# A change to a kernel

A Trainium2 kernel in Tile. Each change is traced through the code before it is run; then its result is given, and at the end why.

## The inputs

From the reference program:

~~~python
D_MODEL = 2048
BATCH = 1
SEQ = 512
DEPTH = 1
HEAD_DIM = 128
FOX_HEADS = 8
RET_HEADS = 8
FOX_WIDTH = FOX_HEADS * HEAD_DIM
RET_WIDTH = RET_HEADS * HEAD_DIM
N_BRANCH = 2
Q_BLOCK = 128
RET_CHUNK = 128
N_GROUPS = 4
EXPERTS_PER_GROUP = 8
N_EXPERTS = N_GROUPS * EXPERTS_PER_GROUP
TOP_K = 2
D_EXPERT = 512
EXPERT_BLOCK = 128
ROPE_BASE = 10000.0
EPS = 1e-6
IN_WIDTH = 3 * FOX_WIDTH + FOX_HEADS + 4 * RET_WIDTH + N_BRANCH * D_MODEL
kernel_name = 'fox_retnet_hier_moe_block'
_drawn_inputs = setup_inputs
def setup_inputs(seed: int = 0) -> dict:
    key = jax.random.key(seed)
    ks = jax.random.split(key, 20)
    f32 = jnp.float32
    nrm = lambda k, shape, scale: jax.random.normal(k, shape, f32) * scale
    x = jax.random.normal(ks[0], (BATCH, SEQ, D_MODEL), f32)
    offsets = jax.random.randint(ks[1], (BATCH, 1), 0, 1024, dtype=jnp.int32)
    positions = offsets + jnp.arange(SEQ, dtype=jnp.int32)[None, :]
    return {
        'x': x,
        'positions': positions,
        'norm_mix_w': 1.0 + nrm(ks[2], (DEPTH, D_MODEL), 0.02),
        'w_in': nrm(ks[3], (DEPTH, D_MODEL, IN_WIDTH), D_MODEL ** -0.5),
        'fox_b_f': 2.0 + nrm(ks[4], (DEPTH, FOX_HEADS), 0.1),
        'ret_gn_w': 1.0 + nrm(ks[5], (DEPTH, RET_WIDTH), 0.02),
        'w_branch': nrm(ks[6], (DEPTH, N_BRANCH, FOX_WIDTH, D_MODEL), FOX_WIDTH ** -0.5),
        'b_gate': nrm(ks[7], (DEPTH, N_BRANCH, D_MODEL), 0.01),
        'w_out': nrm(ks[8], (DEPTH, D_MODEL, D_MODEL), D_MODEL ** -0.5),
        'norm_ffn_w': 1.0 + nrm(ks[9], (DEPTH, D_MODEL), 0.02),
        'w_router_group': nrm(ks[10], (DEPTH, D_MODEL, N_GROUPS), D_MODEL ** -0.5),
        'b_router_group': nrm(ks[11], (DEPTH, N_GROUPS), 0.01),
        'w_router_expert': nrm(ks[12], (DEPTH, D_MODEL, N_EXPERTS), D_MODEL ** -0.5),
        'b_router_expert': nrm(ks[13], (DEPTH, N_EXPERTS), 0.01),
        'w1': nrm(ks[14], (DEPTH, N_EXPERTS, D_MODEL, D_EXPERT), D_MODEL ** -0.5),
        'w3': nrm(ks[15], (DEPTH, N_EXPERTS, D_MODEL, D_EXPERT), D_MODEL ** -0.5),
        'w2': nrm(ks[16], (DEPTH, N_EXPERTS, D_EXPERT, D_MODEL), D_EXPERT ** -0.5),
        'norm_final_w': 1.0 + nrm(ks[17], (D_MODEL,), 0.02),
    }
def setup_inputs(seed=0):
    import zlib
    import numpy as np
    out = dict(_drawn_inputs(seed))
    spreads = {}
    factors = {'ret_gn_w': 4.189,
     'b_gate': 8.0,
     'b_router_group': 22.255,
     'b_router_expert': 4.861,
     'norm_final_w': 7.997,
     'fox_b_f': 3.283,
     'norm_ffn_w': 3.441}
    for name, (base, spread) in spreads.items():
        noise = np.random.default_rng([zlib.crc32(name.encode()), seed]).standard_normal(out[name].shape)
        drawn = base * np.exp(spread * noise) if base else spread * noise
        out[name] = jnp.asarray(drawn.astype(out[name].dtype))
    for name, factor in factors.items():
        out[name] = (out[name] * factor).astype(out[name].dtype)
    return out
~~~

## The kernel

This version passes the check below. Parts that the changes do not touch are left out, as marked.

~~~python
# ... lines 1 to 3 stand in the diff
import concourse.tile as tile
from concourse import mybir
from concourse.bass import ds, IndirectOffsetOnAxis
from concourse.masks import make_identity
from concourse._compat import with_exitstack
F32 = mybir.dt.float32
F32R = mybir.dt.float32r
BF = mybir.dt.bfloat16
I32 = mybir.dt.int32
AF = mybir.ActivationFunctionType
OP = mybir.AluOpType
AX = mybir.AxisListType
PSUM = bass.MemoryType.PSUM
DRAM = bass.MemoryType.DRAM
P = 128
D = 2048
T = 512
NT = T // P
KT = D // P
H = 8
NG = 4
EPG = 8
NE = 32
DE = 512
SLOTS = 64
# ... lines 29 to 32 left out
def units_a():
# ... lines 34 to 42 left out
    for j in range(KT):
        u += [("g0", j, 0), ("g1", j, 0)]
    u += [("br", j, 0) for j in range(KT)]
# ... lines 46 to 48 left out
class Stream:
    def __init__(self, tc, raw, split):
        self.tc, self.nc, self.raw, self.split = tc, tc.nc, raw, split
        self.src, self.cur, self.half = None, None, 2
    def first(self, src):
        self.cur, self.half = self.raw.tile([P, 2, 2048], F32, name="wraw"), 0
        self.src = src
    def unit(self, src_of=None, after=None, whole=False):
        nc = self.nc
        if self.half == 2:
            self.cur, self.half = self.raw.tile([P, 2, 2048], F32, name="wraw"), 0
            nc.sync.dma_start(self.cur, src_of())
        w = self.cur[:, self.half, :]
# ... lines 62 to 69 stand in the diff
                nc.scalar.copy(hi, w)
                nc.vector.tensor_sub(lo, w, hi.bitcast(F32))
            self.half += 1
            return hi, lo
        if self.src is not None:
            n = 512 if self.half == 0 else 2048
        for q in range(2048 // n):
            c = slice(q * n, (q + 1) * n)
            if self.src is not None:
                nc.sync.dma_start(w[:, c], self.src[:, self.half, c])
                if n < 2048:
                    self.fill(q)
            nc.scalar.copy(hi[:, c], w[:, c])
            nc.vector.tensor_sub(lo[:, c], w[:, c], hi[:, c].bitcast(F32))
        self.half += 1
        if self.half == 2:
            self.src = None
        return hi, lo
def bcast_rows(src, off, n):
    return bass.AP(tensor=src.tensor, offset=src.offset + off, ap=[[0, P], [1, n]])
def rsqrt(nc, pool, v, n):
# ... lines 91 to 93 left out
    nc.vector.tensor_scalar(w.bitcast(I32), t.bitcast(I32), -1.0, float(0x5F3759DF),
                            op0=OP.mult, op1=OP.add)
    for _ in range(3):
        if n == 1:
            nc.vector.scalar_tensor_tensor(t, w, v, w, op0=OP.mult, op1=OP.mult)
# ... lines 99 to 101 left out
        nc.vector.tensor_scalar(t, t, -0.5, 1.5, op0=OP.mult, op1=OP.add)
# ... lines 103 to 105 left out
def hybrid_block(ctx, tc, a, out):
    nc = tc.nc
    order = units_a()
    pool = lambda name, bufs=1, **k: tc.tile_pool(name=name, bufs=bufs, **k)
    hold = lambda name, bufs=1, **k: ctx.enter_context(pool(name, bufs, **k))
    def b3(ap, *shape):
        return ap.to_broadcast([P] + list(shape))
    ctx.enter_context(tc.manual_schedule(engines={mybir.EngineType.SP}))
# ... lines 114 to 116 left out
    raw = hold("raw", 2)
    split = hold("split", 2)
    stream = Stream(tc, raw, split)
    pos = [0]
    def unit(kind, i, g=0, after=None):
        assert order[pos[0]] == (kind, i, g), (order[pos[0]], kind, i, g)
        k = pos[0]
        pos[0] += 1
        if k == 0:
            stream.first(a["wA"][0].rearrange("p (u n) -> p u n", u=2))
        return stream.unit(lambda: a["wA"][k // 2].rearrange("p (u n) -> p u n", u=2), after)
    nmw = consts.tile([P, KT], F32, name="nmw")
    nc.sync.dma_start(nmw, a["norm_mix_w"])
    ident = consts.tile([P, P], F32, name="ident")
    make_identity(nc, ident)
    nfw = consts.tile([P, KT], F32, name="nfw")
    nc.gpsimd.dma_start(nfw, a["norm_ffn_w"])
    NR = NG + NE
    gates_d = [[dram.tile([P, T], F32, name=f"gate{n}_{j}") for j in range(KT)] for n in range(2)]
    c_d = dram.tile([H, T], F32, name="c_d")
    ybuf = dram.tile([2 * T, D], F32, name="ybuf")
    scL = ExitStack()
    xin = scL.enter_context(pool("xload", 3, side="right"))
    scO = ExitStack()
    vp = scO.enter_context(pool("v", 8, reuse_waits="tile"))
    scX = ExitStack()
    xp = scX.enter_context(pool("xn", 1))
    xh = xp.tile([P, KT, T], F32R, name="xh")
    xl = xp.tile([P, KT, T], F32R, name="xl")
    scP = ExitStack()
    pj = scP.enter_context(pool("pj", 4, space=PSUM))
    psS = scP.enter_context(pool("psS", 2, space=PSUM))
    psT = scP.enter_context(pool("psT", 2, space=PSUM))
    scT = ExitStack()
    ca = scT.enter_context(pool("ca", 1, reuse_waits="tile"))
    at = scT.enter_context(pool("at", 2, reuse_waits="tile"))
    def work(name, shape=(P, T), dtype=F32):
        return at.tile(list(shape), dtype, name=name, tag="work", bufs=6)
# ... lines 155 to 157 left out
    def load_x(g, part=None):
# ... lines 159 to 161 left out
        parts = range(4) if part is None else (part,)
        nc.sync.dma_start(xt[:, parts[0]:parts[-1] + 1], a["xT"][:, 4 * g + parts[0]:4 * g + parts[-1] + 1])
        for kk in parts:
            k = 4 * g + kk
            nc.scalar.activation(xh[:, k], xt[:, kk], AF.Copy, scale=nmw[:, k:k + 1])
            nc.vector.scalar_tensor_tensor(xl[:, k], xt[:, kk], nmw[:, k:k + 1], xh[:, k].bitcast(F32),
                                           op0=OP.mult, op1=OP.subtract)
    stream.fill = lambda q: load_x(0, q)
    def inv_rms():
        ss = small.tile([P, NT], F32, name="ss4")
        for t in range(NT):
            xt = xin.tile([P, D], F32, name="xt")
            nc.sync.dma_start(xt, a["x"][t * P:(t + 1) * P])
            nc.scalar.activation(xt, xt, AF.Square, accum_out=ss[:, t:t + 1])
        nc.vector.tensor_scalar(ss, ss, 1.0 / D, EPS, op0=OP.mult, op1=OP.add)
        nc.vector.tensor_copy(rcol, rsqrt(nc, small, ss, NT))
        rr = psT.tile([P, NT, P], F32, name="pt")
        for t in range(NT):
            nc.tensor.matmul(rr[:, t], rcol[:, t:t + 1].to_broadcast([P, P]), ident, start=True, stop=True)
        nc.scalar.copy(rrow, rr.rearrange("p a b -> p (a b)"))
    def proj_T(kind, i):
        hi, lo = unit(kind, i)
        acc = pj.tile([P, T], F32, name="acc")
        for k in range(KT):
            wh, wl = hi[:, k * P:(k + 1) * P], lo[:, k * P:(k + 1) * P]
            nc.tensor.matmul(acc, wh, xh[:, k], start=(k == 0), stop=False)
            nc.tensor.matmul(acc, wh, xl[:, k], start=False, stop=False)
            nc.tensor.matmul(acc, wl, xh[:, k], start=False, stop=(k == KT - 1))
        return acc
    def proj_V(kind, q):
        v = [vp.tile([P, T], F32, name="v") for _ in range(NT)]
        accs = [pj.tile([P, T], F32, name="acc") for _ in range(NT)]
        for g in range(4):
            if kind == "fv" and q == 0 and g:
                load_x(g)
            hi, lo = unit(kind, q, g)
            for t in range(NT):
                for kk in range(4):
                    k = 4 * g + kk
                    s = slice(t * P, (t + 1) * P)
                    wh, wl = hi[:, kk * T:(kk + 1) * T], lo[:, kk * T:(kk + 1) * T]
                    nc.tensor.matmul(accs[t], xh[:, k, s], wh, start=(k == 0), stop=False)
                    nc.tensor.matmul(accs[t], xh[:, k, s], wl, start=False, stop=False)
                    nc.tensor.matmul(accs[t], xl[:, k, s], wh, start=False, stop=(k == KT - 1))
        if kind == "fv" and q == 0:
            inv_rms()
        for t in range(NT):
            nc.scalar.activation(v[t], accs[t], AF.Copy, scale=rcol[:, t:t + 1])
# ... lines 210 to 212 left out
    def decay():
        wf = xin.tile([P, KT, H], F32, name="wf", bufs=1)
        nc.gpsimd.dma_start(wf, a["w_f"])
        wfs = xin.tile([P, KT, 40], F32R, name="wfs", bufs=1)
        zz = work("zz", (P, KT, 24))
# ... lines 218 to 221 left out
        acc = pj.tile([P, T], F32, name="acc")
        for k in range(KT):
            nc.tensor.matmul(acc[:40], wfs[:, k], xh[:, k], start=(k == 0), stop=False)
            nc.tensor.matmul(acc[:40], wfs[:, k], xl[:, k], start=False, stop=(k == KT - 1))
# ... lines 226 to 231 left out
        nc.scalar.copy(e, acc[32:40])
        nc.vector.tensor_add(z, acc[0:H], e)
        nc.vector.tensor_mul(z, z, rrow[0:H])
        nc.vector.tensor_scalar_add(z, z, bf)
        nc.vector.scalar_tensor_tensor(e, z, -1.0, z, op0=OP.mult, op1=OP.max)
        nc.scalar.activation(e, e, AF.Exp, scale=-1.0)
# ... lines 238 to 240 left out
        nc.vector.tensor_tensor_scan(c, e, m, 0.0, op0=OP.mult, op1=OP.add)
        nc.gpsimd.dma_start(c_d, c)
        pt = psT.tile([P, 4, P], F32, name="pt")
        for t in range(NT):
            nc.tensor.transpose(pt[:, t, :H], c[:, t * P:(t + 1) * P], ident[:H, :H])
        nc.vector.tensor_copy(cq, pt[:, :, :H])
    zero = at.tile([P, P], F32, name="zero", bufs=1)
    nc.gpsimd.memset(zero, 0.0)
    def fox_head(h, v):
        acc = proj_T("fq", h)
        qT = at.tile([P, T], F32, name="qT")
        nc.vector.scalar_tensor_tensor(qT, acc, 1.0 / math.sqrt(P), rrow, op0=OP.mult, op1=OP.mult)
        acc = proj_T("fk", h)
        kT = at.tile([P, T], F32, name="kT")
        nc.vector.tensor_mul(kT, acc, rrow)
        ck = at.tile([P, T], F32, name="ck", bufs=1)
        nc.gpsimd.dma_start(ck, bcast_rows(c_d, h * T, T))
        po = psT.tile([P, 4, P], F32, name="pt")
        hs = slice((h % 4) * P, (h % 4 + 1) * P)
        for t in range(NT):
            n = (t + 1) * P
            ts_ = slice(t * P, n)
# ... lines 263 to 265 left out
            nc.vector.scalar_tensor_tensor(s[:, :n], S[:, :n], cq[:, t, h:h + 1], ck[:, :n],
                                           op0=OP.add, op1=OP.subtract)
# ... lines 268 to 275 left out
            rs = small.tile([P, 1], F32, name="rs")
            nc.vector.reciprocal(rs, sm)
            nc.vector.tensor_scalar_mul(s[:, :n], s[:, :n], rs)
            pp = psS.tile([P, T], F32, name="S")
            for j in range(t + 1):
                nc.tensor.transpose(pp[:, j * P:(j + 1) * P], s[:, j * P:(j + 1) * P], ident)
# ... lines 282 to 286 left out
        done = nc.scalar.copy(oT[h], po.rearrange("p a b -> p (a b)"))
        with tc.issue_after(done.ins):
            nc.scalar.dma_start(ybuf[h * P:(h + 1) * P].rearrange("p (a b) -> p a b", b=P),
                                zero[:, None, :].to_broadcast([P, D // P, P]))
    def rope_tables():
# ... lines 292 to 296 left out
        kk = work("kk")
# ... lines 298 to 301 left out
        nc.vector.tensor_scalar(kk, ang, 1.0 / (2 * math.pi), 12582912.0, op0=OP.mult, op1=OP.add)
        nc.vector.tensor_scalar(kk, kk, 12582912.0, None, op0=OP.subtract)
        c1, c2 = 6.28125, 2029.0 / 2 ** 20
        for c in (c1, c2, 2 * math.pi - c1 - c2):
            nc.vector.scalar_tensor_tensor(ang, kk, -c, ang, op0=OP.mult, op1=OP.add)
# ... lines 307 to 309 left out
        nc.vector.scalar_tensor_tensor(kk, ang, -1.0, ang, op0=OP.mult, op1=OP.max)
        nc.vector.tensor_scalar(kk, kk, -1.0, math.pi / 2, op0=OP.mult, op1=OP.add)
        nc.scalar.activation(cos, kk, AF.Sin)
# ... lines 313 to 315 left out
    def rotate(acc, cos, sin, name):
        sw = work("sw")
        nc.scalar.copy(sw[0:64], acc[64:128])
        nc.scalar.copy(sw[64:128], acc[0:64])
        r = at.tile([P, T], F32, name=name)
        nc.vector.tensor_mul(r, acc, cos)
# ... lines 322 to 324 left out
    def ret_head(h, v, cos, sin, gnw):
        qr = rotate(proj_T("rq", h), cos, sin, "qT")
        kr = rotate(proj_T("rk", h), cos, sin, "kT")
        acc = proj_T("rg", h)
        rg = work("rg")
        sg = work("sg")
        nc.vector.tensor_mul(rg, acc, rrow)
        nc.scalar.activation(sg, rg, AF.Sigmoid)
        nc.vector.tensor_mul(rg, rg, sg)
# ... lines 334 to 349 left out
        st = small.tile([P, NT, 6], F32, name="st")
        mv = small.tile([P, NT, 2], F32, name="mv")
        for t in range(NT):
            nc.vector.bn_stats(st[:, t], po[:, t])
            nc.vector.bn_aggr(mv[:, t], st[:, t])
        ve = small.tile([P, NT], F32, name="ve")
        nc.vector.tensor_scalar(ve, mv[:, :, 1], EPS, None, op0=OP.add)
        r = rsqrt(nc, small, ve, NT)
        on = work("on", (P, NT, P))
        for t in range(NT):
            nc.vector.tensor_scalar(on[:, t], po[:, t], mv[:, t, 0:1], r[:, t:t + 1],
                                    op0=OP.subtract, op1=OP.mult)
        pp = psS.tile([P, T], F32, name="S")
        for t in range(NT):
            nc.tensor.transpose(pp[:, t * P:(t + 1) * P], on[:, t], ident)
        nc.vector.scalar_tensor_tensor(oT[H + h], pp, gnw[:, h:h + 1], rg, op0=OP.mult, op1=OP.mult)
# ... lines 366 to 368 left out
    o_pool = scA.enter_context(pool("oT", 1, side="right", reuse_waits="tile"))
# ... lines 370 to 382 left out
    bg = ca.tile([P, 2, KT], F32, name="bg")
    nc.gpsimd.dma_start(bg, a["b_gate"])
    for j in range(KT):
        for n in range(2):
            acc = proj_T(f"g{n}", j)
            g = work("gs")
            nc.vector.tensor_mul(g, acc, rrow)
# ... lines 390 to 392 left out
    def split_o(pl, tag, i):
        oh.append(pl.tile([P, T], F32R, name=f"oh{i}", tag=tag))
        ol.append(pl.tile([P, T], F32R, name=f"ol{i}", tag=tag))
        hi = nc.scalar.copy(oh[i], oT[i])
        lo = nc.vector.tensor_sub(ol[i], oT[i], oh[i].bitcast(F32))
        return lo.ins, hi.ins
# ... lines 399 to 402 left out
    os_pool = scO.enter_context(pool("os", 2 * (2 * H - NT), reuse_waits="tile"))
    done = []
    for i in range(NT, 2 * H):
        done.append(split_o(os_pool, "os", i))
    scA.close()
    scM = ExitStack()
    mp = scM.enter_context(pool("mT", 1, side="right", reuse_waits="tile"))
    mh = [mp.tile([P, T], F32R, name=f"mh{j}") for j in range(KT)]
    ml = [mp.tile([P, T], F32R, name=f"ml{j}") for j in range(KT)]
    with pool("mtmp", 2, reuse_waits="tile") as mt:
        for j in range(KT):
            hi, lo = unit("br", j, after=done[3] if j == 1 else None)
            gs, bs = [], []
            for n in range(2):
                g = mt.tile([P, T], F32, name=f"g{n}")
                nc.gpsimd.dma_start(g, gates_d[n][j])
                gs.append(g)
                b = pj.tile([P, T], F32, name="acc")
                for k in range(H):
                    i = n * H + k
                    wh, wl = hi[:, i * P:(i + 1) * P], lo[:, i * P:(i + 1) * P]
# ... lines 424 to 426 left out
                bs.append(b)
            nc.vector.tensor_mul(gs[0], bs[0], gs[0])
            nc.vector.tensor_mul(gs[1], bs[1], gs[1])
            nc.vector.tensor_add(gs[0], gs[0], gs[1])
            nc.scalar.copy(mh[j], gs[0])
            nc.vector.tensor_sub(ml[j], gs[0], mh[j].bitcast(F32))
    scO.close()
    hp = hold("h3", 1, reuse_waits="tile")
    h3 = [hp.tile([P, NT, D], BF, name=f"h3_{i}") for i in range(3)]
    rp = [hold("route", 1, reuse_waits="tile")]
# ... lines 437 to 441 left out
    slot1 = rp[0].tile([P, 2, SLOTS], F32, name="slot1")
    nc.gpsimd.iota(slot1, pattern=[[0, 2], [1, SLOTS]], base=1, channel_multiplier=0,
# ... lines 444 to 461 left out
    nc.vector.tensor_add(sum100, ident[:, :NR], ident[:, 64:64 + NR])
    def f(name, *shape):
        return rp[0].tile([P] + list(shape), F32, name=name)
    with pool("wr", 1, reuse_waits="tile") as wrp, pool("ht", 2, reuse_waits="tile") as ht:
        wr = wrp.tile([P, KT, NR], F32, name="wr")
        nc.gpsimd.dma_start(wr, a["w_router"])
        nc.vector.tensor_mul(wr, wr, b3(nfw[:, :, None], KT, NR))
        wrs = wrp.tile([P, KT, 100], F32R, name="wrs")
        zr = ht.tile([P, KT, 28], F32, name="zr", tag="l1", bufs=1)
# ... lines 471 to 475 left out
        lgs = ht.tile([P, T], F32, name="l1", bufs=1)
        for c in range(4):
            cs = slice(c * T, (c + 1) * T)
            accs = [pj.tile([P, T], F32, name="acc") for _ in range(NT)]
            hc = ht.tile([P, NT, T], F32, name="hc", bufs=1)
            nc.gpsimd.dma_start(hc, a["x"].rearrange("(t p) d -> p t d", p=P)[:, :, cs])
            def residual(t):
                nc.vector.tensor_add(hc[:, t], accs[t], hc[:, t])
            def squares(t):
                sq = ht.tile([P, T], BF, name="sq", bufs=1)
                nc.scalar.activation(sq, hc[:, t], AF.Square, accum_out=ssh[:, t, c:c + 1])
            def turned(blocks):
                pt = psS.tile([P, T], F32, name="S")
                for n, (k, t) in enumerate(blocks):
                    nc.tensor.transpose(pt[:, n * P:(n + 1) * P], hc[:, t, k * P:(k + 1) * P], ident)
                hh = ht.tile([P, T], F32R, name="hh")
                hl = ht.tile([P, T], F32R, name="hl")
                nc.scalar.copy(hh, pt)
                nc.vector.tensor_sub(hl, pt, hh.bitcast(F32))
                return hh, hl
            def logits(d, p, hh, hl):
                nc.tensor.matmul(lg[p][:100], wrs[:, d], hh, start=(d == 0), stop=False)
                nc.tensor.matmul(lg[p][:100], wrs[:, d], hl, start=False, stop=(d == KT - 1))
            def halves(a, i):
                return (x[:, 2 * i * P:(2 * i + 2) * P] for x in a)
            def pair_logits(p, parts):
                for n, hhl in enumerate(parts):
                    for i in range(2):
                        logits(4 * c + 2 * n + i, p, *halves(hhl, i))
                i = nc.scalar.copy(lgs[:100, 2 * p * P:(2 * p + 2) * P], lg[p][:100])
# ... lines 506 to 511 left out
            def split_h(t):
                nc.scalar.copy(h3[0][:, t, cs], hc[:, t])
                nc.gpsimd.tensor_sub(hc[:, t], hc[:, t], h3[0][:, t, cs])
                nc.scalar.copy(h3[1][:, t, cs], hc[:, t])
                nc.gpsimd.tensor_sub(h3[2][:, t, cs], hc[:, t], h3[1][:, t, cs])
            last = c == 3
            for g in range(4):
                hi, lo = unit("wo", c, g)
                for t in range(NT):
                    if last and g == 3 and t == 3:
                        residual(0), residual(1)
                        p01 = pair(0)
                    for kk in range(4):
                        k = 4 * g + kk
                        s = slice(t * P, (t + 1) * P)
                        wh, wl = hi[:, kk * T:(kk + 1) * T], lo[:, kk * T:(kk + 1) * T]
                        nc.tensor.matmul(accs[t], mh[k][:, s], wh, start=(k == 0), stop=False)
                        nc.tensor.matmul(accs[t], mh[k][:, s], wl, start=False, stop=False)
                        nc.tensor.matmul(accs[t], ml[k][:, s], wh, start=False, stop=(k == KT - 1))
            if last:
# ... lines 532 to 535 left out
                logits_out = pair_logits(1, p23)
                for t in range(NT):
                    squares(t)
            else:
# ... lines 540 to 542 left out
                for k in range(4):
                    hhl = turned([(k, t) for t in range(NT)])
                    for p in range(2):
                        logits(4 * c + k, p, *halves(hhl, p))
# ... lines 547 to 550 left out
        nc.vector.tensor_scalar(vh, vh, 1.0 / D, EPS, op0=OP.mult, op1=OP.add)
        rh = rsqrt(nc, rp[0], vh, NT)
        nc.vector.tensor_mul(L, pv, b3(rh[:, :, None], NT, NR))
        nc.vector.tensor_add(L, L, b3(br[:, None, :], NT, NR))
    scM.close()
    scP.close()
    scC = ExitStack()
    rp[0] = scC.enter_context(pool("route2", 1, reuse_waits="tile"))
    idb = rp[0].tile([P, P], BF, name="idb")
    nc.gpsimd.tensor_copy(idb, ident)
    fold = rp[0].tile([P, P], F32, name="fold")
    half = P // 2
    nc.vector.tensor_add(fold[:, :half], ident[:, :half], ident[:, half:])
    nc.vector.tensor_add(fold[:, half:], ident[:, :half], ident[:, half:])
    iota32 = rp[0].tile([P, NE], F32, name="iota32")
    nc.gpsimd.iota(iota32, pattern=[[1, NE]], base=0, channel_multiplier=0,
                   allow_small_or_imprecise_dtypes=True)
    def first_max(src, *n):
# ... lines 569 to 571 left out
        tags.append(x)
        m, s, m2, oh = f(x + "m", *n[:-1]), scr.get(n) or f(x + "s", *n), f(x + "n", *n[:-1]), f(x + "o", *n)
        scr[n] = s
        rv = rev[:, :n[-1]]
        for _ in n[:-1]:
            rv = rv.unsqueeze(1)
        nc.vector.reduce_max(m, src, axis=AX.X)
        nc.vector.tensor_tensor(s, src, spread(m), op=OP.is_equal)
# ... lines 580 to 584 left out
    LE = L[:, :, NG:].rearrange("p t (g j) -> p t g j", g=NG)
    LE2 = f("LE2", NT, NG, EPG)
    _, oh1 = first_max(LE, NT, NG, EPG)
    gm, ohg = first_max(L[:, :, :NG], NT, NG)
    nc.vector.scalar_tensor_tensor(LE2, oh1, NEG, LE, op0=OP.mult, op1=OP.add)
    _, oh2 = first_max(LE2, NT, NG, EPG)
    A1 = f("A1", NT, NG, EPG)
    A = rp[0].tile([P, NT, NE], BF, name="A")
    A2 = aux[:, :, 8:40]
    ohg_b = b3(ohg[:, :, :, None], NT, NG, EPG)
# ... lines 595 to 597 left out
    psA = scC.enter_context(pool("psA", 2, space=PSUM))
    psG = scC.enter_context(pool("psG", 2, space=PSUM))
    psR = scC.enter_context(pool("psR", 2, space=PSUM))
    psY = scC.enter_context(pool("psY", 2, space=PSUM))
    rk = psY.tile([P, NT, NE], F32, name="rk", tag="y")
    for t in range(NT):
        for u in range(t):
            nc.tensor.matmul(rk[:, t], ones, A[:, u], start=(u == 0), stop=False)
        nc.tensor.matmul(rk[:, t], upper, A[:, t], start=(t == 0), stop=True)
    rank1 = f("rank1", NT, NE)
    nc.vector.scalar_tensor_tensor(rank1, rk, 1.0, A, op0=OP.add, op1=OP.mult)
    def split3(dst, src):
        r = f("s3", NT)
        nc.vector.tensor_copy(dst[:, :, 0], src)
        nc.vector.tensor_sub(r, src, dst[:, :, 0])
        nc.vector.tensor_copy(dst[:, :, 1], r)
        nc.vector.tensor_sub(dst[:, :, 2], r, dst[:, :, 1])
    split3(aux, rh)
    fwk = rp[0].tile([KT, P], F32, name="fwk")
# ... lines 617 to 624 stand in the diff
        for t in range(NT):
            i = eng.tensor_scalar(S[:, t], slot1.rearrange("p a b -> p (a b)"), rsel[:, t:t + 1], None,
                                  op0=OP.is_equal)
        gathering.append(i.ins)
        ax = psY.tile([P, 40], F32, name="ax", tag="y")
        for t in range(NT):
# ... lines 631 to 637 stand in the diff
            for d in range(8):
                for t in range(NT):
                    for i in range(3):
# ... lines 641 to 650 stand in the diff
                nc.tensor.matmul(ws, S[:, t], auxw[:, t], start=(t == 0), stop=(t == NT - 1))
            wsl = cp.tile([P, 1], F32, name="wsl", bufs=1)
            nc.vector.reduce_sum(wsl, ws, axis=AX.X)
            sp = psR.tile([P, NT, P], F32, name="tr")
            for t in range(NT):
                nc.tensor.matmul(sp[:, t], S[:, t], idb, start=True, stop=True)
            sT = cp.tile([P, NT, P], F32R, name="sT", bufs=1)
            nc.scalar.copy(sT, sp)
            return xs, rs, (wsl, sT)
        ix = cp.tile([P, 1], F32, name="ix", bufs=3)
        idx = cp.tile([P, 1], I32, name="idx", bufs=3)
# ... lines 662 to 753 stand in the diff
        cnt = psY.tile([P, NE], F32, name="cnt", tag="y")
        for t in range(NT):
            nc.tensor.matmul(cnt, ones, A[:, t], start=(t == 0), stop=(t == NT - 1))
        nb, gt, en = f("nb", NE), f("gt", NE), f("en", NE)
        nc.vector.tensor_scalar(nb, cnt, float(SLOTS), None, op0=OP.is_gt)
        for i in range(2, T // SLOTS):
            nc.vector.tensor_scalar(gt, cnt, float(i * SLOTS), None, op0=OP.is_gt)
            nc.vector.tensor_add(nb, nb, gt)
        nc.vector.memset(gt, 1.0)
        nc.vector.tensor_tensor_scan(en, gt, nb, 0.0, op0=OP.mult, op1=OP.add)
        sta, it = f("sta", NE), f("it", 1)
        nc.vector.tensor_sub(sta, en, nb)
        nc.vector.memset(it, 0.0)
        nblk = rp[0].tile([P, 1], I32, name="nblk")
        nc.vector.tensor_copy(nblk, en[:, NE - 1:NE])
# ... lines 769 to 775 stand in the diff
                j = 4 * g + k
                nc.tensor.matmul(b[:, k], ident[:KT, j:j + 1].to_broadcast([KT, P]), fwk, start=True, stop=True)
            nc.scalar.copy(fw[:, g * T:(g + 1) * T], b.rearrange("p a b -> p (a b)"))
        return fw
    def mixing():
        def softmax_parts(src, m, n, name):
            s, z = f(name + "x", NT, n), f(name + "z", NT)
            nc.vector.tensor_sub(s, src, b3(m[:, :, None], NT, n))
            nc.scalar.activation(s, s, AF.Exp)
            nc.vector.reduce_sum(z, s, axis=AX.X)
            nc.vector.reciprocal(z, z)
            return s, z
        _, pg = softmax_parts(L[:, :, :NG], gm, NG, "pg")
# ... lines 789 to 793 left out
        nc.vector.tensor_mul(pe, pe, b3(pz[:, :, None], NT, EPG))
        wt, wsum = f("wt", 2, NT), f("wsum", NT)
        for n, one in enumerate((A1, A2.rearrange("p t (g j) -> p t g j", g=NG))):
            nc.vector.tensor_mul(sel, one, b3(pe[:, :, None, :], NT, NG, EPG))
            nc.vector.reduce_sum(wt[:, n], sel, axis=AX.XY)
        nc.vector.tensor_add(wsum, wt[:, 0], wt[:, 1])
        nc.vector.reciprocal(wsum, wsum)
        nc.vector.tensor_mul(wsum, wsum, pg)
        for n in range(2):
            nc.vector.tensor_mul(wt[:, n], wt[:, n], wsum)
        wl, w2 = f("wl", NT), f("wl2", NT)
        nc.vector.tensor_mul(wl, wt[:, 0], A1.rearrange("p t g j -> p t (g j)")[:, :, NE - 1])
        nc.vector.tensor_mul(w2, wt[:, 1], A2[:, :, NE - 1])
# ... lines 807 to 819 stand in the diff
        if e == 12:
            with tc.issue_after(last_ins[-1].ins):
# ... lines 822 to 855 stand in the diff
                cs = slice(c * T, (c + 1) * T)
                pr = psY.tile([P, T], F32, name="y") if c % 2 else psA.tile([P, T], F32, name="ab")
                for i in range(3):
                    nc.tensor.matmul(pr, idb, h3[i][:, t, cs], start=(i == 0), stop=False)
                if c:
                    nc.tensor.matmul(pr, dg, y1[c], start=False, stop=False)
                nc.tensor.matmul(pr, sT[:, t], ys[:, cs], start=False, stop=True)
                nc.vector.scalar_tensor_tensor(r[:, cs], y0[c], wtf[:, 0, t:t + 1], pr,
                                               op0=OP.mult, op1=OP.add)
                if not c:
                    nc.vector.scalar_tensor_tensor(r[:, cs], y1[c], wtf[:, 1, t:t + 1], r[:, cs],
                                                   op0=OP.mult, op1=OP.add)
                nc.scalar.activation(pr, r[:, cs], AF.Square, accum_out=ss[:, c:c + 1])
                if c > 1:
                    nc.gpsimd.tensor_mul(r[:, cs], r[:, cs], fw[:, cs])
            v = small.tile([P, 1], F32, name="v1")
            nc.vector.reduce_sum(v, ss, axis=AX.X)
            nc.vector.tensor_scalar(v, v, 1.0 / D, EPS, op0=OP.mult, op1=OP.add)
            w = rsqrt(nc, small, v, 1)
            for c in (2, 0, 3, 1):
                cs = slice(c * T, (c + 1) * T)
                if c < 2:
                    nc.vector.scalar_tensor_tensor(r[:, cs], r[:, cs], w, fw[:, cs], op0=OP.mult, op1=OP.mult)
                else:
                    nc.scalar.activation(r[:, cs], r[:, cs], AF.Copy, scale=w)
            for c in (2, 0):
                cs = slice(c * T, (c + 2) * T)
# ... lines 883 to 889 stand in the diff
            nc.vector.tensor_scalar(ind, sta, it, None, op0=OP.is_le)
            nc.vector.tensor_scalar(tmp, en, it, None, op0=OP.is_gt)
            nc.vector.tensor_mul(ind, ind, tmp)
            nc.vector.tensor_mul(tmp, ind, iota32)
            nc.vector.reduce_sum(e1, tmp, axis=AX.X)
            nc.vector.tensor_copy(eid, e1)
            nc.vector.tensor_mul(tmp, ind, sta)
            nc.vector.reduce_sum(base, tmp, axis=AX.X)
            nc.vector.tensor_sub(base, it, base)
            nc.vector.tensor_scalar(base, base, 1.0, float(SLOTS), op0=OP.add, op1=OP.mult)
            rsel, tmp4 = f("rsel", NT), f("tmp4", NT, NE)
            nc.vector.tensor_mul(tmp4, rank1, b3(ind[:, None, :], NT, NE))
            nc.vector.reduce_sum(rsel, tmp4, axis=AX.X)
            nc.vector.tensor_scalar(rsel, rsel, base, None, op0=OP.subtract)
            nc.vector.tensor_scalar_add(it, it, 1.0)
            def is2(c):
                nc.vector.tensor_mul(tmp, c, ind)
                r = cp.tile([P, 1], F32, name="is2")
# ... lines 908 to 921 stand in the diff
    import numpy as np
    c = np.ascontiguousarray
    w = {k: np.asarray(v) for k, v in i.items()}
    win = w["w_in"][0].reshape(KT, P, -1)
    off = {"fq": 0, "fk": 1024, "fv": 2048, "rq": 3080, "rk": 4104, "rv": 5128, "rg": 6152,
           "g0": 7176, "g1": 7176 + 2048}
    wb = w["w_branch"][0].reshape(2 * H, P, D)
    wo = w["w_out"][0].reshape(KT, P, D)
    order = units_a()
    wa = np.empty((len(order) // 2, P, 2, 2048), np.float32)
    for n, (kind, j, g) in enumerate(order):
        if kind in ("fv", "rv"):
            s = win[4 * g:4 * g + 4, :, off[kind] + 512 * j:off[kind] + 512 * (j + 1)]
        elif kind == "br":
            s = wb[:, :, 128 * j:128 * (j + 1)]
        elif kind == "wo":
# ... lines 938 to 941 left out
    wm = np.empty((NE, 6, P, 2, 2048), np.float32)
    for n, k in enumerate(("w1", "w3")):
        s = w[k][0].reshape(NE, 2, 2, 4, P, DE)
        wm[:, 2 * n:2 * n + 2] = s.transpose(0, 1, 4, 2, 3, 5).reshape(NE, 2, P, 2, 2048)
    s = w["w2"][0].reshape(NE, 4, P, 2, 2, 512)
    wm[:, 4:6] = s.transpose(0, 3, 2, 4, 1, 5).reshape(NE, 2, P, 2, 2048)
# ... lines 948 to 953 left out
    return {
        "x": c(w["x"][0]), "positions": c(w["positions"]), "norm_mix_w": c(w["norm_mix_w"].reshape(KT, P).T),
        "xT": c(w["x"][0].T.reshape(KT, P, T).transpose(1, 0, 2)),
        "wA": wa.reshape(-1, P, 4096), "wM": wm.reshape(NE, 6, P, 4096),
        "w_f": c(win[:, :, 3072:3080].transpose(1, 0, 2)), "fox_b_f": c(w["fox_b_f"].reshape(H, 1)),
        "ret_gn_w": c(w["ret_gn_w"].reshape(H, P).T),
        "b_gate": c(w["b_gate"].reshape(2, KT, P).transpose(2, 0, 1)),
        "norm_ffn_w": c(w["norm_ffn_w"].reshape(KT, P).T),
        "w_router": c(np.concatenate([w["w_router_group"][0], w["w_router_expert"][0]], 1)
                      .reshape(KT, P, NG + NE).transpose(1, 0, 2)),
        "b_router": c(np.concatenate([w["b_router_group"], w["b_router_expert"]], 1)),
        "norm_final_w": c(w["norm_final_w"].reshape(1, D)),
        "rope": rope, "decay": c(dec.astype(np.float32)),
    }
def kernel(**inputs):
    import concourse.bacc as _bacc
    import concourse.tile as _tile
    from concourse import mybir as _mybir
    from concourse.bass_utils import run_bass_kernel_spmd as _run
    nc = _bacc.Bacc("TRN2", target_bir_lowering=False, num_devices=1)
    arrays, args = {}, {}
    for name, v in layout(inputs).items():
        arrays[f"in_{name}_dram"] = v
        args[name] = nc.dram_tensor(f"in_{name}_dram", v.shape, _mybir.dt.from_np(v.dtype),
                                    kind="ExternalInput").ap()
    out = nc.dram_tensor("out_0_dram", (T, D), F32, kind="ExternalOutput").ap()
    with _tile.TileContext(nc, schedule_with_timeline_sim=True) as tc:
        hybrid_block(tc, args, out)
    r = _run(nc, [arrays], core_ids=[0])
    return r.results[0]["out_0_dram"].reshape(1, T, D)
~~~

## The check

Each version is built for the chip and then run in the instruction-level simulator with its race detector on. The run must end, and the outputs must be finite and agree with the reference within bounds. A version can fail by a data race, a semaphore race, a deadlock, NaN or inf, wrong values, a read of memory that it has not written, or a refusal by the build. The simulator fills memory that was never written with NaN and refuses most reads of bytes that still belong to an earlier tile. Tile gives a tile its slot at its first write; tiles of one tag take their slots in the order in which the code first writes them, while other ready work may be reordered; a deadlock over slots is found when the kernel is built.

## Change 1, to the kernel above

~~~diff
--- before.py
+++ after.py
@@ -1,3 +1,4 @@
+import itertools
 import math
 from contextlib import ExitStack
 import concourse.bass as bass
@@ -62,8 +63,8 @@
         if whole:
             self.half += 1
             return w, None
-        hi = self.split.tile([P, 2048], F32R, name="whi")
-        lo = self.split.tile([P, 2048], F32R, name="wlo")
+        hl = self.split.tile([P, 2, 2048], F32R, name="whl")
+        hi, lo = hl[:, 0], hl[:, 1]
         n = 2048
         if after is not None:
             with self.tc.issue_after(after[0]), self.tc.issue_after(after[1]):
@@ -617,8 +618,7 @@
     nc.gpsimd.dma_start(fwk, a["norm_final_w"].rearrange("o (k p) -> (o k) p", p=P))
     auxw = rp[0].tile([P, NT, 3], BF, name="auxw")
     cp = scC.enter_context(pool("cx", 2, reuse_waits="tile"))
-    raw2 = scC.enter_context(pool("raw2", 1, reuse_waits="tile"))
-    split2 = scC.enter_context(pool("split2", 1, reuse_waits="tile"))
+    raw2 = scC.enter_context(pool("raw2", 2, reuse_waits="tile"))
     gathering = []
     def prep(rsel, is2, eng, late=False):
         S = cp.tile([P, NT, P], BF, name="S")
@@ -631,7 +631,7 @@
             nc.tensor.matmul(ax, S[:, t], aux[:, t], start=(t == 0), stop=(t == NT - 1))
         rs = cp.tile([P, 1], F32, name="rs", bufs=3)
         nc.vector.reduce_sum(rs, ax[:, 0:3], axis=AX.X)
-        xs = cp.tile([P, KT, 2, SLOTS], F32R, name="xs")
+        xs = cp.tile([P, KT, SLOTS], F32, name="xs")
         for g in range(2):
             ks = slice(8 * g, 8 * g + 8)
             gp = psG.tile([P, 8, SLOTS], F32, name="gp")
@@ -641,10 +641,7 @@
                         nc.tensor.matmul(gp[:, d], h3[i][:, t, (8 * g + d) * P:(8 * g + d + 1) * P],
                                          S[:, t, :SLOTS], start=(t == 0 and i == 0),
                                          stop=(t == NT - 1 and i == 2))
-            xg = cp.tile([P, 8, SLOTS], F32, name="xg", bufs=1)
-            nc.vector.tensor_mul(xg, gp, b3(nfw[:, ks, None], 8, SLOTS))
-            nc.scalar.copy(xs[:, ks, 0], xg)
-            nc.vector.tensor_sub(xs[:, ks, 1], xg, xs[:, ks, 0].bitcast(F32))
+            nc.vector.tensor_mul(xs[:, ks], gp, b3(nfw[:, ks, None], 8, SLOTS))
         if late:
             ws = psY.tile([P, 3], F32, name="ws", tag="y")
             for t in range(NT):
@@ -662,92 +659,71 @@
         nc.vector.reduce_sum(ix, ax[:, 3:6], axis=AX.X)
         nc.vector.scalar_tensor_tensor(idx, ix, 4096.0, is2(ax[:, 8:40]), op0=OP.add, op1=OP.add)
         return xs, rs, idx
-    def parts_mm(acc, st, hi, lo, k, first, last):
-        cs = slice(k * DE, (k + 1) * DE)
-        if lo is None:
-            nc.tensor.matmul(acc, st.bitcast(F32), hi[:, cs], start=first, stop=last)
-        else:
-            nc.tensor.matmul(acc, st, hi[:, cs], start=first, stop=False)
-            nc.tensor.matmul(acc, st, lo[:, cs], start=False, stop=last)
-    def gemm1(blk, unit):
+    def halves_mm(acc, st, w, first, last):
+        for m in range(2):
+            nc.tensor.matmul(acc[m * SLOTS:(m + 1) * SLOTS], st, w[m], start=first, stop=last)
+    def gemm1(blk, pieces):
         xs, rs, idx = blk
-        res = []
-        for n in range(2):
-            acc = psA.tile([P, DE], F32, name="ab")
-            for g in range(4):
-                hi, lo = unit()
-                for kk in range(4):
-                    k = 4 * g + kk
-                    st = xs[:, k].rearrange("p a b -> p (a b)")
-                    parts_mm(acc, st, hi, lo, kk, k == 0, k == KT - 1)
-            sb = cp.tile([P, DE], F32, name=f"ab{n}", bufs=1)
-            if n == 0:
-                nc.scalar.activation(sb, acc, AF.Copy, scale=rs)
-            else:
-                nc.vector.tensor_scalar_mul(sb, acc, rs)
-            tr = psR.tile([P, 4, P], F32, name="tr")
-            for k in range(4):
-                nc.tensor.matmul(tr[:, k], sb[:, k * P:(k + 1) * P], fold, start=True, stop=True)
-            res.append(tr)
+        acc = psA.tile([P, DE], F32, name="ab")
+        for g in range(4):
+            w = next(pieces)
+            for kk in range(4):
+                k = 4 * g + kk
+                halves_mm(acc, xs[:, k], [w[:, m, kk * DE:(kk + 1) * DE] for m in range(2)],
+                          k == 0, k == KT - 1)
+        sb = cp.tile([P, DE], F32, name="ab", bufs=1)
+        nc.scalar.activation(sb, acc, AF.Copy, scale=rs)
+        tr = psR.tile([P, 4, P], F32, name="tr")
+        for k in range(4):
+            nc.tensor.transpose(tr[:, k], sb[:, k * P:(k + 1) * P], ident)
         sg = cp.tile([P, 4, SLOTS], F32, name="sg", bufs=1)
-        nc.scalar.activation(sg, res[0][:, :, :SLOTS], AF.Silu)
-        gg = cp.tile([P, 4, SLOTS], F32, name="gg", bufs=1)
-        nc.vector.tensor_mul(gg, res[1][:, :, :SLOTS], sg)
-        gs = cp.tile([P, 4, 2, SLOTS], F32R, name="gs")
-        last_ins.append(nc.scalar.copy(gs[:, :, 0], gg))
-        last_ins.append(nc.vector.tensor_sub(gs[:, :, 1], gg, gs[:, :, 0].bitcast(F32)))
+        nc.scalar.activation(sg, tr[:, :, :SLOTS], AF.Silu)
+        gs = cp.tile([P, 4, SLOTS], F32, name="gs")
+        last_ins.append(nc.vector.tensor_mul(gs, tr[:, :, SLOTS:], sg))
         return gs, idx
     last_ins = []
     yp = []
-    def gemm2(blk, unit, late=False):
+    def gemm2(blk, pieces, late=False):
         gs, idx = blk
         if late:
             wsl, sT = idx
             ys = yp[0].tile([P, D], F32R, name="ys")
         else:
             ysb = yp[0].tile([SLOTS, D], F32, name="ysb")
-        for c in range(4):
-            hi, lo = unit()
+        for q in range(2):
+            w = next(pieces)
             y = psY.tile([P, DE], F32, name="y")
             for k in range(4):
-                st = gs[:, k].rearrange("p a b -> p (a b)")
-                parts_mm(y, st, hi, lo, k, k == 0, k == 3)
-            yt = cp.tile([SLOTS, DE], F32, name="yt")
-            cs = slice(c * DE, (c + 1) * DE)
-            if late:
-                nc.scalar.activation(yt, y[SLOTS:], AF.Copy, scale=wsl[SLOTS:])
-                nc.vector.scalar_tensor_tensor(yt, y[:SLOTS], wsl[:SLOTS], yt, op0=OP.mult, op1=OP.add)
-                nc.scalar.copy(ys[:SLOTS, cs], yt)
-                nc.vector.tensor_sub(ys[SLOTS:, cs], yt, ys[:SLOTS, cs].bitcast(F32))
-            else:
-                nc.scalar.copy(yt, y[SLOTS:])
-                nc.vector.tensor_add(ysb[:, cs], y[:SLOTS], yt)
+                halves_mm(y, gs[:, k], [w[:, m, k * DE:(k + 1) * DE] for m in range(2)], k == 0, k == 3)
+            for m in range(2):
+                ym = y[m * SLOTS:(m + 1) * SLOTS]
+                cs = slice((2 * q + m) * DE, (2 * q + m + 1) * DE)
+                if late:
+                    yt = cp.tile([SLOTS, DE], F32, name="yt")
+                    nc.scalar.activation(yt, ym, AF.Copy, scale=wsl[m * SLOTS:(m + 1) * SLOTS])
+                    nc.scalar.copy(ys[:SLOTS, cs], yt)
+                    nc.vector.tensor_sub(ys[SLOTS:, cs], yt, ys[:SLOTS, cs].bitcast(F32))
+                elif m:
+                    nc.vector.tensor_copy(ysb[:, cs], ym)
+                else:
+                    nc.scalar.copy(ysb[:, cs], ym)
         if late:
             return sT, ys
         nc.gpsimd.indirect_dma_start(
             out=ybuf, out_offset=IndirectOffsetOnAxis(ap=idx[:SLOTS, :1], axis=0),
             in_=ysb, in_offset=None, bounds_check=2 * T - 1, oob_is_err=False)
-    class Turn:
-        def __init__(self, pools, then=None):
-            self.pools, self.then, self.n = pools, then or pools, {}
-        def tile(self, *args, name, **kw):
-            n = self.n[name] = self.n.get(name, -1) + 1
-            if n >= len(self.pools):
-                n, self.pools, self.n[name] = 0, self.then, 0
-            return self.pools[n].tile(*args, name=name, **kw)
-    early = pool("early", 1, reuse_waits="tile")
-    stream.raw = Turn([raw, raw, raw2, raw, early.__enter__()], [raw, raw2, raw])
-    stream.split = Turn([split, split, split2])
-    def unit_of(e, first, late=(), whole=()):
-        n = [0]
-        left = iter([p for p in range(first, 6 if first else 4) for _ in range(2)])
-        def nxt():
-            p = next(left)
-            n[0] += 1
-            return stream.unit(lambda: a["wM"][e, p].rearrange("p (u n) -> p u n", u=2),
-                               after=late[1] if late and n[0] - 1 in late[0] else None,
-                               whole=n[0] - 1 in whole)
-        return nxt
+    loads = iter(itertools.cycle([raw, raw, split, split, raw2, raw2]))
+    def piece_tile(pl):
+        return pl.tile([P, 2, 2048], F32, name="wraw", tag="whl" if pl is split else "wraw")
+    def w13(we, g):
+        return we.rearrange("(m q) p (u n) -> m q u p n", m=3, u=2)[:2, g // 2, g % 2].rearrange("m p n -> p m n")
+    def w2(we, q):
+        return we[4 + q].rearrange("p (u n) -> p u n", u=2)
+    def pieces_of(e, part):
+        for i in range(2 if part else 4):
+            w = piece_tile(next(loads))
+            nc.sync.dma_start(w, (w2 if part else w13)(a["wM"][e], i))
+            yield w
     def prep_e(e):
         return prep(rank1[:, :, e], lambda c: c[:, e:e + 1], nc.gpsimd if e else nc.vector, e == NE - 1)
     def extra_blocks():
@@ -769,7 +745,7 @@
         eid = rp[0].tile([P, 1], I32, name="eid")
         return nblk, eid, sta, en, it
     def spread_fw():
-        fw = cp.tile([P, D], F32, name="fw", tag="xs")
+        fw = yp[0].tile([P, D], F32, name="fw")
         for g in range(4):
             b = psR.tile([P, 4, P], F32, name="tr")
             for k in range(4):
@@ -807,13 +783,14 @@
         nc.vector.tensor_add(wl, wl, w2)
         split3(auxw, wl)
         return wt
+    yp.append(scC.enter_context(pool("yout", 1, reuse_waits="tile")))
     x0 = prep_e(0)
     prev = None
     for e in range(NE):
         if e == NE - 1:
-            gemm2(prev, unit_of(e - 1, 4))
+            gemm2(prev, pieces_of(e - 1, 1))
             fw = spread_fw()
-        cur = gemm1(x0, unit_of(e, 0, () if e else ((1, 2), (gathering[0], logits_out.ins))))
+        cur = gemm1(x0, pieces_of(e, 0))
         if e == 8:
             with tc.issue_after(last_ins[-1].ins):
                 nblk, eid, sta, en, it = extra_blocks()
@@ -822,34 +799,26 @@
                 wtf = mixing()
         if e + 1 < NE:
             x0 = prep_e(e + 1)
-        if e == 1:
-            early.__exit__(None, None, None)
-            yp.append(scC.enter_context(pool("yout", 1, reuse_waits="tile")))
         if 0 < e < NE - 1:
-            gemm2(prev, unit_of(e - 1, 4))
+            gemm2(prev, pieces_of(e - 1, 1))
         prev = cur
     def diagonals():
-        dgs = cp.tile([P, NT, P], F32, name="dgs", tag="ab0", bufs=1)
+        dgs = cp.tile([P, NT, P], F32, name="dgs", tag="ab", bufs=1)
         for t in range(NT):
             nc.gpsimd.tensor_scalar_mul(dgs[:, t], ident, wtf[:, 1, t:t + 1])
         return dgs
     dgs = diagonals()
-    sT, ys = gemm2(prev, unit_of(NE - 1, 4, ((2, 3), [i.ins for i in last_ins[-1:-3:-1]]), (1,)), True)
+    sT, ys = gemm2(prev, pieces_of(NE - 1, 1), True)
     yv = ybuf.rearrange("(t p k) d -> t p k d", p=P, k=2)
     def combine(dgs, first=False):
         def load_y(t):
-            if first and t == NT - 1:
-                halves = [pl.tile([P, 2, D // 2], F32, name="ylast", tag="whi") for pl in (split, split2)]
-                for n in range(2):
-                    nc.sync.dma_start(halves[n], yv[t][:, :, n * D // 2:(n + 1) * D // 2])
-                return [[halves[c // 2][:, k, c % 2 * T:(c % 2 + 1) * T] for c in range(4)] for k in range(2)]
-            yb = stream.raw.tile([P, 2, D], F32, name="wraw")
+            yb = piece_tile(next(loads) if first else raw)
             nc.sync.dma_start(yb, yv[t])
             return [[yb[:, k, c * T:(c + 1) * T] for c in range(4)] for k in range(2)]
         ybs = [load_y(t) for t in range(NT)] if first else None
         for t in range(NT):
             y0, y1 = ybs[t] if first else load_y(t)
-            r = stream.split.tile([P, D], F32, name="wlo")
+            r = raw2.tile([P, D], F32, name="res", tag="wraw")
             dg = dgs[:, t]
             ss = small.tile([P, 4], F32, name="ss4")
             for c in (2, 3, 0, 1):
@@ -883,7 +852,6 @@
                 nc.sync.dma_start(out[t * P:(t + 1) * P, cs], r[:, cs])
     combine(dgs, True)
     n_extra = nc.values_load(nblk[0:1, 0:1], min_val=0, max_val=MAXBLK)
-    stream.raw, stream.split = raw2, split2
     with tc.If(n_extra > 0):
         with tc.For_i(0, n_extra, 1):
             ind, tmp, e1, base = f("ind", NE), f("tmp", NE), f("e1", 1), f("base", 1)
@@ -908,14 +876,13 @@
                 nc.vector.reduce_sum(r, tmp, axis=AX.X)
                 return r
             ev = nc.values_load(eid[0:1, 0:1], engines=[mybir.EngineType.SP], min_val=0, max_val=NE - 1)
-            def unit_dyn(first):
-                left = iter([p for p in range(first, 6 if first else 4) for _ in range(2)])
-                def nxt():
-                    p = next(left)
-                    src = a["wM"][ds(ev, 1), p].rearrange("e p (u n) -> (e p) u n", u=2)
-                    return stream.unit(lambda: src)
-                return nxt
-            gemm2(gemm1(prep(rsel, is2, nc.vector), unit_dyn(0)), unit_dyn(4))
+            def pieces_dyn(part):
+                we = a["wM"][ds(ev, 1)].rearrange("e q p n -> (e q) p n")
+                for i in range(2 if part else 4):
+                    w = piece_tile(raw2)
+                    nc.sync.dma_start(w, (w2 if part else w13)(we, i))
+                    yield w
+            gemm2(gemm1(prep(rsel, is2, nc.vector), pieces_dyn(0)), pieces_dyn(1))
         combine(diagonals())
     scC.close()
 def layout(i):
~~~

### Trace

1. The hunks in order:
   - `itertools` is imported.
   - `Stream.unit` takes one `whl` tile [P,2,2048] F32R in place of `whi` and `wlo`.
   - `raw2` goes to 2 bufs and `split2` goes away.
   - `xs` becomes [P,16,64] F32, and `xg` with its split is dropped.
   - `halves_mm`, `gemm1` and `gemm2` use fp32 operands and put two 64-row results in one PSUM bank (`ab`, `y`). One `ab` SBUF tile replaces `ab0` and `ab1`; `gg` is gone and `gs` is F32.
   - `Turn`, `early` and `unit_of` give way to a pool cycle, `piece_tile`, `w13`, `w2` and `pieces_of`.
   - `fw` moves to pool `yout`, which now opens before `prep_e(0)`.
   - `dgs` takes tag `ab`. `combine` loads through `piece_tile` and puts `r` in `raw2`.
   - The dynamic loop gets `pieces_dyn`.

2. `hi, lo = hl[:, 0], hl[:, 1]`: each is [P,2048], so `hi[:, c]` and `hi.bitcast(F32)` keep their shapes. The slot is taken at the first `nc.scalar.copy` into `hi`. `lo` is written by a subtraction that reads `hi`, so it always follows. The two halves now free together, after the matmuls of the unit, with 2 slots as before. No new wait cycle appears.

3. Do the weight pieces hold what the matmuls index? In `layout`, w1 and w3 become [NE, q, P, u, kk, 512] with k = 8q+4u+kk, w1 at pieces 0 and 1 and w3 at 2 and 3. `w13` splits 6 into m=3, q=2, takes m<2, q=g//2, u=g%2, and gives [P,2,2048]. For g=0 that is pieces 0 and 2, u=0, k=0..3. For g=1, u=1, k=4..7. For g=3, pieces 1 and 3, u=1, k=12..15. In `gemm1`, `k = 4 * g + kk` agrees, and `w[:, 0]` is w1 and `w[:, 1]` is w3.

4. w2 is laid out as [q, P, m, k, 512] with column 1024q+512m. `we[4 + q]` gives w[:, m, k*512:...], and the result goes to `cs` from (2q+m)*512: 0, 512, 1024, 1536. All four quarters of `ysb` are written. The names `w2` in `mixing` and `w` in `combine` are local to those functions, so the outer `w2` is not rebound.

5. PSUM flags: `halves_mm` writes rows 0:64 with start at k=0, then rows 64:128 with start at k=0, both in one bank. Does the second start clear the first group's bits? The Trainium skill, page on PSUM, makes the zero region the bank times the quadrants written. m=0 owns quadrants 0 and 1 and m=1 owns 2 and 3, so neither touches the other. The same holds for `y` over k=0..3. Both matmuls have K=128 and share one row tile; they differ only in column tile (0 and 64), which that page allows in one bank. An output start of 64 is also a permitted column position.

6. Operands: stationary [128,64] F32, moving [128,512] F32, output 512 fp32 = 2048 bytes, one bank. Both operands are F32, so no rounded F32R operand is fed by a plain DMA.

7. Row meaning after gemm1: `acc` rows 0:64 are slots for w1 and 64:128 the same slots for w3. `scale=rs` needs rs[64+s] = rs[s]. `slot1` is an iota with pattern [[0,2],[1,64]], so S repeats its 64 columns and `ax`, hence `rs`, repeats. The transpose with full `ident` gives tr[:, k, 0:64] = w1 and 64:128 = w3. `Silu` reads the first and `tensor_mul` the second. That product has one PSUM input and one SBUF input, which is legal. The old `fold` is no longer needed, since there are no hi and lo rows to add.

8. gemm2 evacuation: for m=1, `tensor_copy(ysb[:, cs], ym)` reads partitions 64..127 and writes 0..63. In the late path the scalar engine reads `ym` with `wsl[64:128]` on matching partitions; `wsl` repeats as `rs` does. `ys[:64]` gets the rounded value and `ys[64:]` the remainder. `sT` comes from S with repeated columns, so rows 64.. add the remainder. ScalarE and VectorE reading one `y` bank is serialised by Tile's bank tracking.

9. Slots of the cycle: raw, raw, split, split, raw2, raw2. Loads total 32*6 = 192, a multiple of 6. The last six, 186..191, take all six slots; 190 and 191 (gemm2 of expert 31) are in `raw2`. `combine(first)` then takes raw, raw, split, split: four distinct slots for four `ybs` all live at once. `r` takes `raw2` with tag `wraw`, two slots, once gemm2's matmuls release them. Does the SP order deadlock? After the first six, which wait for earlier users of their slots' bytes, each load's slot waits for matmuls of a piece six earlier, whose inputs need no later SP instruction. The four `ybs` loads wait for scatters issued by gpsimd, also earlier. No cycle.

10. Tags: `tag="whl"` equals the default from `name="whl"`, 16 KiB each, and F32 and F32R have equal size. `res` of 8 KiB fits a 16 KiB slot. `dgs` is 2 KiB in tag `ab`, also 2 KiB; gemm1 of expert 31 is traced before it. In the dynamic part `ab` is taken after the first `dgs` was last used by `combine`, and `diagonals()` comes after the loop.

11. Space per partition: `raw2`+`split2` was 16+16 KiB and is now 32. `yout` was 16 and is 24 with `fw`. `xs` loses 8, `xg` 2, one `ab` 2, `gg` 1, `gs` 2. The net is -7 KiB against the later state. Early on, `early` (16) is replaced by `yout` (24), and the 15 saved cover the 8 added.

12. `fw` lives in its own tag of `yout`, written in `spread_fw` and read by both combines. Nothing else takes that tag, so the loop's `xs` tiles cannot claim it. `yp` is filled before the first gemm2 and before `spread_fw`.

13. `last_ins[-1]` is still a VectorE instruction, so the `issue_after` edges at e==8 and e==12 keep their engine. The edges dropped with `unit_of` queued split copies that no longer exist; data waits remain Tile's.

14. Dynamic loop: `a["wM"][ds(ev, 1)]` merges e=1 with q=6 to [6,P,4096], and the same `w13` and `w2` apply. Six loads go over two `raw2` slots, each from the third on waiting for the matmuls of the load two before. The second `combine` loads from `raw`, free by then, and `r` uses `raw2` after the loop's pieces. Output rows are rewritten under tracked dependencies.

15. The riskiest new access is the pair of interleaved accumulation groups in one bank at rows 0 and 64. The quadrant-wise zero region closes it. Left-out lines near 280 and 366 do not appear to touch renamed tiles. The forecast is a pass, with some doubt over how the build treats fp32 matmuls at column 64, where the Trainium skill does not single them out.

Verdict before the run: it passes the check (chance of passing: 80 in 100).

### Result

The version passed the check. It also gave the right result on a Trainium2 chip.

## Why change 1 passed

A near version deadlocked:

~~~text
DeadlockException: Deadlock detected!
Tile ysb_19293 (needed by I-18983, BassTileLoopBlock from kernel.py::856) is waiting for a slot of tag 'ysb' (without tag= or offset=, a tile's tag is its name) of pool 'yout' (bufs=2); all of that tag's slots are held by fw_18607, ys_18689.
If the tiles on a line above must be live at the same time, raise bufs= for their tag or give some of them another tag.
  line 947, in kernel: with _tile.TileContext(nc, schedule_with_timeline_sim=True) as tc:
~~~

From that version to this one:

~~~diff
--- before.py
+++ after.py
@@ -688,5 +688,5 @@
         if late:
             wsl, sT = idx
-            ys = yp[0].tile([P, D], F32R, name="ys", tag="ysb")
+            ys = yp[0].tile([P, D], F32R, name="ys")
         else:
             ysb = yp[0].tile([SLOTS, D], F32, name="ysb")
@@ -746,5 +746,5 @@
         return nblk, eid, sta, en, it
     def spread_fw():
-        fw = yp[0].tile([P, D], F32, name="fw", tag="ysb")
+        fw = yp[0].tile([P, D], F32, name="fw")
         for g in range(4):
             b = psR.tile([P, 4, P], F32, name="tr")
@@ -784,5 +784,5 @@
         split3(auxw, wl)
         return wt
-    yp.append(scC.enter_context(pool("yout", 2, reuse_waits="tile")))
+    yp.append(scC.enter_context(pool("yout", 1, reuse_waits="tile")))
     x0 = prep_e(0)
     prev = None
~~~

The easiest break is slot lifetime in `yout`. `spread_fw` writes `fw`, and the late `gemm2` writes `ys`. Both are read in the first `combine` and again by `combine(diagonals())` under `tc.If(n_extra > 0)`, after `tc.For_i`. Inside that loop, `gemm2(gemm1(...), pieces_dyn(1))` takes the non-late path and needs `ysb`, so all three must have room together.

The near version gave `fw` and `ys` `tag="ysb"` in a pool with `bufs=2`. Its message says `ysb_19293`, needed by the loop block, waits for a slot while `fw_18607` and `ys_18689` hold all of them. Neither can be released before the loop, because a read after it remains. That is the rule, given by the code's lifetimes and the message. The build ended there, so nothing reached a chip.

Here `name="fw"`, `name="ys"` and `name="ysb"` each give their own tag, since a tile without `tag=` or `offset=` takes its name. `bufs=1` then provides three slots of 8 KiB, 24 KiB in all against 16 KiB. The loop's `ysb` waits only for the previous `ysb`, whose scatter is already issued.

The other major risk, two accumulation groups in one PSUM bank, is kept apart by `acc[m * SLOTS:(m + 1) * SLOTS]`: rows 0 to 63 and 64 to 127 lie in different quadrants, and the Trainium skill's PSUM page clears bits by bank and quadrant.

The trace in hindsight. The forecast was right. Steps 5 and 12 carried most of it: the quadrant split in PSUM, and `fw` in its own tag. Step 12 names only "the loop's xs tiles" as a rival and never asks whether the loop's `ysb` finds a slot while `fw` and `ys` are held, which is the fault of the near version. Recounted and correct: 192 loads, with 190 and 191 in `raw2`, and a net of minus 7 KiB. Step 15 rests partly on left-out lines ("do not appear to touch renamed tiles"). Its doubt over fp32 matmuls at column 64 is settled by the build, the simulator pass and the chip run.

To carry over. When tiles of a pool are given shared or separate tags, count for each tag of which the loop body allocates one tile, as `ysb` here, the tiles first written before a dynamic loop and still to be read or written in or after it, and add the one the loop body itself must allocate.
